# A change to a kernel

A Trainium2 kernel in Tile for eight cores. Each change is traced through the code before it is run; then its result is given, and at the end why.

## The inputs

From the reference program:

~~~python
D_MODEL = 1024
BATCH = 1
SEQ = 256
DEPTH = 1
ATT_HEAD_DIM = 128
ATT_HEADS = 8
ATT_WIDTH = ATT_HEADS * ATT_HEAD_DIM
MOBA_BLOCK = 256
MOBA_TOPK = 3
MOBA_QCHUNK = 64
REL_BUCKETS = 32
REL_MAX_DIST = 2048
MLSTM_HEADS = 4
MLSTM_WIDTH = D_MODEL
MLSTM_HEAD_DIM = MLSTM_WIDTH // MLSTM_HEADS
MLSTM_CHUNK = 64
QKV_BLOCK = 4
CONV_WIDTH = 4
MIX_WIDTH = ATT_WIDTH + MLSTM_WIDTH
IN_COLS = 4 * ATT_WIDTH + 2 * MLSTM_WIDTH
RMS_EPS = 1e-6
LN_EPS = 1e-5
kernel_name = "hymba_moba_mlstm_sandwich"
_first_inputs = setup_float32
_narrow_inputs = setup_float32
~~~

The reference program's inputs, by name, type and shape, before any split over the cores:

~~~text
x: bfloat16 [1, 256, 1024]
rel_bias: bfloat16 [32, 8]
g_pre: bfloat16 [1, 1024]
g_post: bfloat16 [1, 1024]
w_in: bfloat16 [1, 1024, 6144]
conv_w: bfloat16 [1, 4, 1024]
conv_b: bfloat16 [1, 1024]
wq_m: bfloat16 [1, 256, 4, 4]
wk_m: bfloat16 [1, 256, 4, 4]
wv_m: bfloat16 [1, 256, 4, 4]
w_if: bfloat16 [1, 3072, 8]
b_if: bfloat16 [1, 8]
mh_norm: bfloat16 [1, 1024]
skip: bfloat16 [1, 1024]
w_out: bfloat16 [1, 2048, 1024]
~~~

## The kernel

This version passes the check below.

~~~python
import math
import ml_dtypes
import numpy as np
from concourse import bass, mybir
F32 = mybir.dt.float32
BF = mybir.dt.bfloat16
ALU = mybir.AluOpType
ACT = mybir.ActivationFunctionType
AX = mybir.AxisListType
G = [list(range(8))]
NEG = -1.0e30
def input_shard_spec():
    eight = ("core_a", "core_b", "hbm")
    four = ("core_a", "core_b")
    return {
        "rel_bias": (None, eight),
        "g_post": (None, eight),
        "conv_w": (None, None, four),
        "conv_b": (None, four),
        "wq_m": (None, four, None, None),
        "wk_m": (None, four, None, None),
        "wv_m": (None, four, None, None),
        "mh_norm": (None, eight),
        "skip": (None, eight),
        "w_out": (None, None, eight),
    }
def _bucket(n):
    if n < 16:
        return n
    v = np.float32(math.log(2048 / 16))
    large = 16 + int(np.float32(np.log(np.float32(n) / np.float32(16))) / v * np.float32(16))
    return min(large, 31)
def _const_main():
    p = np.arange(128)
    ident = np.eye(128)
    J = np.eye(128)[::-1]
    U = (p[:, None] <= p[None, :]).astype(np.float64)
    ones = np.ones((128, 128))
    bd = (p[:, None] // 4 == np.arange(32)[None, :]).astype(np.float64)
    return np.concatenate([ident, J, U, ones, U, bd], axis=1).astype(ml_dtypes.bfloat16)
def _const_rows():
    rep = [(np.arange(64)[:, None] == 32 * b + (np.arange(128) // 4)[None, :]).astype(np.float64) for b in range(2)]
    oh = np.zeros((64, 384))
    for u in range(384):
        if u <= 255:
            oh[_bucket(255 - u), u] = 1.0
        else:
            oh[32, u] = 1.0
    return np.concatenate(rep + [oh], axis=1).astype(ml_dtypes.bfloat16)
def _const_sel():
    t = np.zeros((8, 128, 2))
    for c in range(8):
        t[c, :, c % 2] = 1.0
    return t.astype(ml_dtypes.bfloat16)
def kernel(tc, ins, outs):
    nc = tc.nc
    out = outs[0]
    cm_d = nc.inline_tensor(_const_main(), name="cmain")
    cr_d = nc.inline_tensor(_const_rows(), name="crows")
    cs_d = nc.inline_tensor(_const_sel(), name="csel")
    wdr = nc.dram_tensor("wdr", [1, 384], BF)
    V, S, T, P, Q = nc.vector, nc.scalar, nc.tensor, nc.gpsimd, nc.sync
    ET = mybir.EngineType
    BSET = "natural_log_exp_and_others"
    with (tc.sbuf_pool(name="sb", bufs=1) as sb, tc.psum_pool(name="ps", bufs=1) as ps,
          tc.manual_schedule(engines={ET.PE, ET.Activation, ET.DVE, ET.Pool, ET.SP})):
        def st(shape, dt=BF, name=None):
            return sb.tile(shape, dt, name=name)
        def pt(name, bank, dt=F32):
            return ps.tile([128, 512 if dt == F32 else 1024], dt, name=name, tag=f"bank{bank}")
        x = st([128, 2, 1024], name="x")
        cm = st([128, 672], name="cm")
        ident = st([128, 128], name="ident")
        rows = st([16, 128], name="rows")
        cbc = st([128, 2], name="cbc")
        skc = st([128, 1], name="skc")
        wqkv = st([128, 3, 2, 4], name="wqkv")
        cr = st([64, 640], name="cr")
        relw = st([33, 1], name="relw")
        bif = st([128, 8], name="bif")
        mh = st([128, 128], name="mh")
        gp = st([128, 128], name="gp")
        wxm = [st([128, 4, 256], name=f"wxm{a}") for a in range(2)]
        wifr = st([64, 3, 32], name="wifr")
        sel = st([128, 2], name="sel")
        wo = [st([128, 8, 128], name=f"wo{a}") for a in range(2)]
        hk = st([128, 256], name="hk")
        rg = st([128, 8, 4], F32, name="rg")
        ya_all = st([128, 8, 256], name="ya_all")
        ym_all = [st([128, 8, 128], name=f"ym_all{i}") for i in range(2)]
        fin = [st([128, 8, 128], name=f"fin{i}") for i in range(2)]
        fss = [st([128, 8, 1], F32, name=f"fss{i}") for i in range(2)]
        sgt = st([128, 8, 2, 2], F32, name="sgt")
        ya = st([128, 256], name="ya")
        ym = [st([128, 128], name=f"ym{i}") for i in range(2)]
        yo = [st([128, 128], name=f"yo{i}") for i in range(2)]
        yss = [st([128, 1], F32, name=f"yss{i}") for i in range(2)]
        epsr = st([128, 1], F32, name="epsr")
        lneps = st([128, 1], F32, name="lneps")
        mhalf = st([128, 2], F32, name="mhalf")
        zeros = st([128, 128], F32, name="zeros")
        c25 = st([128, 1], F32, name="c25")
        c80 = st([128, 1], F32, name="c80")
        onef = st([1, 1], F32, name="onef")
        xm = st([128, 2, 260], name="xm")
        vt = st([128, 2, 257], name="vt")
        warm = st([128, 256], name="warm")
        id0 = st([128, 128], name="id0")
        J, U, U1, U1U, bd = (
            cm[:, 128:256], cm[:, 256:384], cm[:, 256:512], cm[:, 256:640], cm[:, 640:672])
        onesb = cm[:, 384:512]
        wj = {n: st([128, 8, 128], name="wj_" + n) for n in "zgqkv"}
        xs = ins["x"][0].rearrange("(a p) d -> p a d", p=128)
        Q.dma_start(out=x[:, 0, :], in_=xs[:, 0, :])
        P.dma_start(out=x[:, 1, :], in_=xs[:, 1, :])
        S.dma_start(out=rows[0:8, :], in_=ins["g_pre"][0].rearrange("(k c) -> k c", c=128))
        S.dma_start(out=rows[8:16, :], in_=ins["conv_w"][0].rearrange("j (b c) -> (j b) c", c=128))
        S.preload_act_table(ACT.Silu)
        V.memset(warm[:], 0.0)
        V.memset(relw[:], NEG)
        V.memset(id0[:], 1.0)
        V.memset(epsr[:], 1e-6)
        V.memset(lneps[:], math.log(1e-5))
        V.memset(mhalf[:], -0.5)
        V.memset(c25[:], 25.0)
        V.memset(c80[:], 80.0)
        V.memset(zeros[:], 0.0)
        V.memset(onef[:], 1.0)
        V.memset(xm[:, :, 0:3], 0.0)
        V.memset(vt[:, :, 256:257], 1.0)
        P.dma_start(out=cr[:], in_=cr_d[:, :])
        def load_qkv(a):
            P.dma_start(out=wqkv[:, a, :, :],
                        in_=ins[("wq_m", "wk_m", "wv_m")[a]][0].rearrange("(b n) i o -> (n i) b o", b=2))
        load_qkv(0)
        load_qkv(1)
        P.affine_select(out=ident[:], in_=id0[:], pattern=[[1, 128]], base=0, channel_multiplier=-1,
                        compare_op=ALU.is_equal, fill=0.0)
        Q.dma_start(out=relw[0:32, :], in_=ins["rel_bias"][:, :])
        pid = Q.partition_id()
        win = ins["w_in"][0].rearrange("(kt p) c -> p kt c", p=128)
        for a in range(2):
            Q.dma_start(out=wxm[a][:], in_=win[:, 4 * a:4 * a + 4, bass.ds(4096 + (pid // 2) * 256, 256)])
        def load_w(n, j, lo=0, hi=8):
            Q.dma_start(out=wj[n][:, lo:hi, :], in_=win[:, lo:hi, bass.ds(1024 * j + pid * 128, 128)])
        load_w("z", 5)
        wif_d = ins["w_if"][0].rearrange("(a h m o) g -> m a h (o g)", a=3, h=4, m=64)
        Q.dma_start(out=wifr[:], in_=wif_d[:, :, bass.ds(pid // 2, 1), :].rearrange("m a h w -> m (a h) w"))
        load_w("q", 0)
        with tc.collective(replica_groups=G, shared_outs=[rg[:], ya_all[:], ym_all[0][:], ym_all[1][:], fin[0][:],
                                                          fin[1][:], fss[0][:], fss[1][:]], sems=8) as cc:
            def bcast(dst, src, k, **kw):
                inc = cc.remote_dma_broadcast_einops(dst[:], src, remote_sem=cc.sems[k], **kw)
                return lambda: cc.wait_inc(cc.sems[k], inc, acquire=[dst[:]])
            pwarm = pt("pwarm", 0)
            def dummy(n, w=256):
                for _ in range(n):
                    T.matmul(pwarm[:, 0:w], lhsT=warm[:, 0:128], rhs=warm[:, 0:w], start=True, stop=True)
            dummy(15)
            pcols = pt("pcols", 5, BF)
            T.transpose(pcols[:, 0:16], rows[:], ident[0:16, 0:16])
            pw = pt("pw", 3)
            T.matmul(pw[0:1, 0:384], lhsT=relw[:], rhs=cr[0:33, 256:640], start=True, stop=True)
            dummy(3)
            cols = st([128, 16], F32, name="cols")
            ss = st([128, 4], F32, name="ss")
            junk = st([128, 2, 512], name="junk")
            junk2 = st([128, 2, 512], name="junk2")
            r = st([128, 2], F32, name="r")
            dr = st([128, 2, 128], name="dr")
            sst = st([128, 2], F32, name="sst")
            for i in range(2):
                S.activation(junk[:, i, :], x[:, i, 0:512], ACT.Square, scale=1.0 / 32, accum_out=ss[:, 2 * i:2 * i + 1])
                V.scalar_tensor_tensor(junk2[:, i, :], x[:, i, 512:1024], 1.0 / 1024, x[:, i, 512:1024],
                                       op0=ALU.mult, op1=ALU.mult, accum_out=ss[:, 2 * i + 1:2 * i + 2])
                V.scalar_tensor_tensor(sst[:, i:i + 1], ss[:, 2 * i:2 * i + 1], 1e-6, ss[:, 2 * i + 1:2 * i + 2],
                                       op0=ALU.add, op1=ALU.add)
                P.tensor_tensor(r[:, i:i + 1], sst[:, i:i + 1], mhalf[:, 0:1], op=ALU.pow)
            V.tensor_copy(cols[:], pcols[:, 0:16])
            wrow = st([1, 384], name="wrow")
            S.copy(wrow[:], pw[0:1, 0:384])
            Q.dma_start(out=wdr[:, :], in_=wrow[:])
            Q.dma_start(out=sel[:], in_=cs_d[bass.ds(pid, 1), :, :].rearrange("c p s -> p (c s)"))
            Q.dma_start(out=cbc[:], in_=ins["conv_b"][0].rearrange("(b c) -> c b", c=128))
            Q.dma_start(out=bif[:], in_=ins["b_if"][0:1, :].to_broadcast([128, 8]))
            Q.dma_start(out=cm[:], in_=cm_d[:, :])
            load_w("k", 1)
            for a in range(2):
                load_w("v", 2, 4 * a, 4 * a + 4)
            Q.dma_start(out=hk[:], in_=bass.AP(wdr[:, :].tensor, 0, [[1, 128], [1, 256]]))
            hT = st([128, 8, 256], name="hT")
            hp = [[pt("hA0", 1), pt("hB0", 2)], [pt("hA1", 4), pt("hB1", 6), pt("hC1", 7)]]
            place = [{k: (k // 4, k % 4) for k in range(8)},
                     {k: (0, k) if k < 4 else ((k - 2) // 2, k % 2) for k in range(8)}]
            for i in range(2):
                V.tensor_scalar(dr[:, i, :], ident[:], r[:, i:i + 1], None, op0=ALU.mult)
                for k in range(8):
                    b_, c_ = place[i][k]
                    T.matmul(hp[i][b_][:, c_ * 128:(c_ + 1) * 128], lhsT=x[:, i, k * 128:(k + 1) * 128],
                             rhs=dr[:, i, :], start=True, stop=True)
            for i in range(2):
                V.tensor_tensor(hT[:, 0:4, i * 128:(i + 1) * 128], hp[i][0][:].rearrange("p (k t) -> p k t", k=4),
                                cols[:, 0:4].unsqueeze(2).to_broadcast([128, 4, 128]), op=ALU.mult)
                for k in (4, 5, 6, 7) if i == 0 else (4, 5):
                    b_, c_ = place[i][k]
                    S.activation(hT[:, k, i * 128:(i + 1) * 128], hp[i][b_][:, c_ * 128:(c_ + 1) * 128], ACT.Copy,
                                 scale=cols[:, k:k + 1])
            V.tensor_tensor(hT[:, 6:8, 128:256], hp[1][2][:, 0:256].rearrange("p (k t) -> p k t", k=2),
                            cols[:, 6:8].unsqueeze(2).to_broadcast([128, 2, 128]), op=ALU.mult)
            load_qkv(2)
            cdiag = st([128, 8, 128], name="cdiag")
            for b in range(2):
                P.tensor_tensor(
                    cdiag[:, 4 * b:4 * b + 4, :], ident[:].unsqueeze(1).to_broadcast([128, 4, 128]),
                    cols[:, 8 + b:16:2].unsqueeze(2).to_broadcast([128, 4, 128]), op=ALU.mult)
            P.dma_start(out=skc[:], in_=ins["skip"][0].rearrange("(b c) -> c b", c=128))
            pxm = [pt("pxm0", 3), pt("pxm1", 1)]
            for i in range(2):
                for b in range(2):
                    for k in range(8):
                        T.matmul(pxm[b][:, i * 128:(i + 1) * 128], lhsT=wxm[k // 4][:, k % 4, b * 128:(b + 1) * 128],
                                 rhs=hT[:, k, i * 128:(i + 1) * 128], start=(k == 0), stop=(k == 7))
            V.tensor_copy(xm[:, 0, 3:259], pxm[0][:, 0:256])
            S.copy(xm[:, 1, 3:259], pxm[1][:, 0:256])
            wqs = st([128, 3, 2, 4], F32, name="wqs")
            V.tensor_scalar(wqs[:], wqkv[:], 0.5, None, op0=ALU.mult)
            psm = pt("psm", 5)
            for b in range(2):
                T.matmul(psm[:, b * 96:(b + 1) * 96], lhsT=cr[0:64, b * 128:(b + 1) * 128],
                         rhs=wifr[:].rearrange("n a w -> n (a w)"), start=True, stop=True)
            nws = st([128, 2], F32, name="nws")
            nwb = st([128, 2], name="nwb")
            V.tensor_reduce(nws[:], wqkv[:, 2, :, :], AX.X, ALU.add)
            V.tensor_scalar(nwb[:], nws[:], -1.0 / 256, None, op0=ALU.mult)
            def proj(n, p_, lo=0, hi=8):
                for k in range(lo, hi):
                    T.matmul(p_[:, 0:256], lhsT=wj[n][:, k, :], rhs=hT[:, k, :], start=(k == 0), stop=(k == 7))
                return p_
            pz = pt("pz", 6)
            proj("z", pz, 0, 4)
            wfq = st([128, 2, 8, 2, 4], F32, name="wfq")
            wfv = st([128, 2, 8, 4], F32, name="wfv")
            for a in range(3):
                V.tensor_tensor(
                    wfq[:, :, :, a, :] if a < 2 else wfv[:],
                    psm[:, 0:192].rearrange("p (b a o g) -> p a b g o", b=2, a=3, o=4)[:, a],
                    wqs[:, a, :, :].unsqueeze(2).to_broadcast([128, 2, 8, 4]), op=ALU.mult)
            wgb = st([128, 2, 2, 8], F32, name="wg")
            wgbb = st([128, 2, 2, 8], name="wgb")
            V.tensor_reduce(wgb[:, 0, :, :].rearrange("p b g -> p (b g)"),
                            wfq[:].rearrange("p b g a o -> p (b g) (a o)"), AX.X, ALU.add)
            V.tensor_reduce(wgb[:, 1, :, :].rearrange("p b g -> p (b g)"), wfv[:].rearrange("p b g o -> p (b g) o"),
                            AX.X, ALU.add)
            V.tensor_copy(wgbb[:], wgb[:])
            bias8 = st([128, 8], F32, name="bias8")
            V.tensor_scalar(bias8[:], bif[:], 0.125, None, op0=ALU.mult)
            pcv = [pt("pcv0", 2), pt("pcv1", 4)]
            for b in range(2):
                for j in range(4):
                    T.matmul(pcv[b][:, 0:256], lhsT=cdiag[:, 4 * b + j, :], rhs=xm[:, b, j:j + 256],
                             start=(j == 0), stop=(j == 3))
            xc = st([128, 2, 256], name="xc")
            for b in range(2):
                S.activation(xc[:, b, :], pcv[b][:, 0:256], ACT.Silu, bias=cbc[:, b:b + 1])
            ws = st([128, 2, 4], name="ws")
            wbd = st([128, 8, 32, 4], name="wbd")
            V.tensor_scalar(ws[:], wqkv[:, 1, :, :], 1.0 / 16, None, op0=ALU.mult)
            mk = st([128, 128], F32, name="mk")
            V.tensor_scalar(mk[:], U, -300.0, 300.0, op0=ALU.mult, op1=ALU.add)
            def bdiag(e, k, src):
                e.tensor_tensor(wbd[:, k, :, :], bd.unsqueeze(2).to_broadcast([128, 32, 4]),
                                src.unsqueeze(1).to_broadcast([128, 32, 4]), op=ALU.mult)
            for k, src in ((0, wqkv[:, 0, 0, :]), (1, wqkv[:, 0, 1, :]), (2, ws[:, 0, :]), (3, ws[:, 1, :])):
                bdiag(V, k, src)
            W = lambda k: wbd[:, k, :, :].rearrange("p n o -> p (n o)")
            wsv = st([128, 2, 2, 4], name="wsv")
            for b in range(2):
                for hf in range(2):
                    q_ = (b + hf) % 2
                    P.tensor_tensor(wsv[:, b, hf, :], wqkv[:, 2, b, :], sel[:, q_:q_ + 1].to_broadcast([128, 4]), op=ALU.mult)
                    bdiag(P, 4 + 2 * b + hf, wsv[:, b, hf, :])
            pg = psm[:, 256:272]
            for i in range(2):
                for b in range(2):
                    T.matmul(pg[:, i * 8:(i + 1) * 8], lhsT=xm[:, b, 3 + i * 128:3 + (i + 1) * 128],
                             rhs=wgbb[:, 1, b, :], start=(i == 0 and b == 0), stop=False)
            proj("z", pz, 4, 8)
            for b in range(2):
                for i in range(2):
                    T.matmul(pg[:, i * 8:(i + 1) * 8], lhsT=xc[:, b, i * 128:(i + 1) * 128],
                             rhs=wgbb[:, 0, b, :], start=False, stop=(i == 1 and b == 1))
            for i in range(2):
                V.tensor_tensor(
                    sgt[:, :, :, i].rearrange("p (h d) f -> p h d f", d=2),
                    pg[:, i * 8:(i + 1) * 8].rearrange("p (f h) -> p h f", f=2).unsqueeze(2).to_broadcast([128, 4, 2, 2]),
                    bias8[:].rearrange("p (f h) -> p h f", f=2).unsqueeze(2).to_broadcast([128, 4, 2, 2]), op=ALU.add)
            V.memset(wj["g"][0:1, 0, 0:1], 0.0)
            wait_g = bcast(rg, sgt[:].rearrange("p s f i -> p s (f i)"), 0, rearrange="R p S f -> S p R f")
            load_w("g", 3)
            for a in range(2):
                Q.dma_start(out=wo[a][:], in_=ins["w_out"][0].rearrange("(a j k) n -> a k j n", a=2, k=128)[a])
            Q.dma_start(out=mh[:], in_=ins["mh_norm"][0:1, :].to_broadcast([128, 128]))
            Q.dma_start(out=gp[:], in_=ins["g_post"][0:1, :].to_broadcast([128, 128]))
            sz = st([128, 256], name="sz")
            S.activation(sz[:], pz[:, 0:256], ACT.Silu)
            S.preload_act_table_set(BSET)
            csk = st([128, 2], name="csk")
            dsk = st([128, 2, 128], name="dsk")
            P.tensor_tensor(csk[:], sel[:], skc[:, 0:1].to_broadcast([128, 2]), op=ALU.mult)
            for b in range(2):
                P.tensor_tensor(dsk[:, b, :], ident[:], csk[:, b:b + 1].to_broadcast([128, 128]), op=ALU.mult)
            pq, pk = pt("pqm", 3), pt("pkm", 1)
            for b in range(2):
                T.matmul(pq[:, b * 256:(b + 1) * 256], lhsT=W(b), rhs=xc[:, b, :], start=True, stop=True)
            for b in range(2):
                T.matmul(pk[:, b * 256:(b + 1) * 256], lhsT=W(2 + b), rhs=xc[:, b, :], start=True, stop=True)
            qm = st([128, 2, 256], name="qm")
            km = st([128, 2, 256], name="km")
            V.tensor_copy(qm[:].rearrange("p b t -> p (b t)"), pq[:])
            V.tensor_copy(km[:].rearrange("p b t -> p (b t)"), pk[:])
            pqa = proj("q", pt("pqa", 6))
            qa = st([128, 256], name="qa")
            ka = st([128, 256], name="ka")
            va = st([128, 2, 128], name="va")
            gmx = st([128, 256], F32, name="gmx")
            ge = st([128, 256], F32, name="ge")
            gs = st([128, 256], name="gs")
            sg = st([128, 256], name="sg")
            S.mul(qa[:], pqa[:, 0:256], 128 ** -0.5)
            pv = [pt("pv0", 7), pt("pv1", 1)]
            nvm = st([128, 2], F32, name="nvm")
            def v_mlstm(i):
                for b in range(2):
                    xi = xm[:, b, 3 + i * 128:3 + (i + 1) * 128]
                    T.matmul(pv[i][:, 0:256], lhsT=xi,
                             rhs=wbd[:, 4 + 2 * b:6 + 2 * b, :, :].rearrange("p h n o -> p (h n o)"),
                             start=(b == 0), stop=(b == 1))
                for b in range(2):
                    T.matmul(pv[i][:, 256:257], lhsT=xm[:, b, 3 + i * 128:3 + (i + 1) * 128], rhs=nwb[:, b:b + 1],
                             start=(b == 0), stop=(b == 1))
            def v_evac(i):
                S.copy(nvm[:, i:i + 1], pv[i][:, 256:257])
                S.activation(vt[:, i, 0:256], pv[i][:, 0:256], ACT.Identity, bias=nvm[:, i:i + 1])
            v_mlstm(0)
            v_mlstm(1)
            pka = pt("pka", 6)
            proj("k", pka, 0, 4)
            wait_g()
            vv = st([128, 4], F32, name="vv")
            nlf = st([128, 2], F32, name="nlf")
            an = st([128, 2], F32, name="an")
            ee = st([128, 2], F32, name="ee")
            ll = st([128, 2], F32, name="ll")
            hi = st([128, 4], name="hi")
            lo = st([128, 4], name="lo")
            M = st([128, 256], F32, name="M")
            ac = st([128, 2], F32, name="ac")
            nF = st([128, 2], F32, name="nF")
            E = st([128, 256], F32, name="E")
            D = st([128, 384], name="D")
            Wm = st([128, 384], name="Wm")
            nm = st([128, 2], F32, name="nm")
            em = st([128, 2], F32, name="em")
            V.tensor_reduce(vv[:], rg[:].rearrange("p r f -> p f r"), AX.X, ALU.add)
            V.scalar_tensor_tensor(an[:], vv[:, 2:4], -1.0, vv[:, 2:4], op0=ALU.mult, op1=ALU.min)
            S.activation(ee[:], an[:], ACT.Exp)
            S.activation(ll[:], ee[:], ACT.Ln, bias=1.0)
            v_evac(0)
            v_evac(1)
            V.tensor_copy(hi[:, 0:2], vv[:, 0:2])
            V.tensor_tensor(lo[:, 0:2], vv[:, 0:2], hi[:, 0:2], op=ALU.subtract)
            for o_ in (hi[:, 2:4], nlf[:]):
                V.scalar_tensor_tensor(o_, vv[:, 2:4], 0.0, ll[:], op0=ALU.min, op1=ALU.subtract, reverse1=True)
            V.tensor_tensor(lo[:, 2:4], nlf[:], hi[:, 2:4], op=ALU.subtract)
            pab = [pt("pab0", 4), pt("pab1", 3)]
            bc = lambda t_, c: t_[:, c:c + 1].to_broadcast([128, 128])
            for i in range(2):
                for t_ in (hi, lo):
                    T.matmul(pab[i][:, 0:128], lhsT=bc(t_, i), rhs=ident[:], start=(t_ is hi), stop=False)
            for t_ in (hi, lo):
                T.matmul(pab[0][:, 0:128], lhsT=bc(t_, 2), rhs=U, start=False, stop=(t_ is lo))
            pf = psm[:, 288:290]
            for t_ in (hi, lo):
                T.matmul(pf[:, 0:2], lhsT=U, rhs=t_[:, 2:4], start=(t_ is hi), stop=False)
            for t_ in (hi, lo):
                T.matmul(pf[:, 1:2], lhsT=onesb, rhs=t_[:, 2:3], start=False, stop=(t_ is lo))
            for t_ in (hi, lo):
                T.matmul(pab[1][:, 0:128], lhsT=bc(t_, 2), rhs=onesb, start=False, stop=False)
                T.matmul(pab[1][:, 0:128], lhsT=bc(t_, 3), rhs=U, start=False, stop=(t_ is lo))
            psc = pt("psc", 2)
            for b in range(2):
                T.matmul(psc[:, 0:256], lhsT=km[:, b, 0:128], rhs=qm[:, b, :], start=(b == 0), stop=(b == 1))
            for b in range(2):
                T.matmul(psc[:, 256:384], lhsT=km[:, b, 128:256], rhs=qm[:, b, 128:256], start=(b == 0), stop=(b == 1))
            proj("k", pka, 4, 8)
            pmc = psm[:, 304:306]
            V.tensor_tensor_scan(M[:, 0:128], pab[0][:, 0:128], zeros[:], 0.0, op0=ALU.max, op1=ALU.max)
            V.tensor_tensor(ac[:], vv[:, 0:2], pf[:, 0:2], op=ALU.add)
            V.scalar_tensor_tensor(E[:, 0:128], M[:, 0:128], ac[:, 0:1], mk[:], op0=ALU.subtract, op1=ALU.max)
            S.activation(D[:, 0:128], E[:, 0:128], ACT.Exp, scale=-1.0)
            S.copy(ka[:], pka[:, 0:256])
            V.tensor_copy(nF[:], pf[:, 0:2])
            V.tensor_tensor_scan(M[:, 128:256], pab[1][:, 0:128], zeros[:], M[:, 127:128], op0=ALU.max, op1=ALU.max)
            V.tensor_tensor(Wm[:, 0:128], psc[:, 0:128], D[:, 0:128], op=ALU.mult)
            V.scalar_tensor_tensor(E[:, 128:256], M[:, 128:256], ac[:, 1:2], mk[:], op0=ALU.subtract, op1=ALU.max)
            S.activation(D[:, 128:256], M[:, 128:256], ACT.Exp, scale=-1.0, bias=ac[:, 0:1])
            S.activation(D[:, 256:384], E[:, 128:256], ACT.Exp, scale=-1.0)
            def m_col(i):
                T.matmul(pmc[:, i:i + 1], lhsT=M[0:1, i * 128:(i + 1) * 128], rhs=onef[:], start=True, stop=True)
            def em_col(i):
                c = slice(i, i + 1)
                V.scalar_tensor_tensor(nm[:, c], pmc[:, c], nF[:, c], c25[:], op0=ALU.subtract, op1=ALU.min, reverse0=True)
                S.activation(em[:, c], nm[:, c], ACT.Exp, scale=2.0, bias=lneps[:])
            pn = [pt("pn0", 4), pt("pn1", 2)]
            pa_ = pt("pa", 6)
            pa = [pa_[:, 0:128], pa_[:, 128:384]]
            pva = pt("pva", 3)
            nmx = st([128, 2], F32, name="nmx")
            sme = st([128, 2], F32, name="sme")
            rse = st([128, 2], F32, name="rse")
            pr = st([128, 2, 256], name="pr")
            dse = st([128, 2, 128], name="dse")
            prT = st([128, 384], name="prT")
            dq = st([128, 2], F32, name="dq")
            sq = st([128, 2], F32, name="sq")
            vd = st([128, 2], F32, name="vd")
            lv = st([128, 2], F32, name="lv")
            f = st([128, 2], F32, name="f")
            jn = st([128, 256], name="jn")
            hn = st([128, 2, 128], name="hn")
            df = st([128, 2, 128], name="df")
            wait_m = [None, None]
            def skip_mm(i):
                for b in range(2):
                    T.matmul(phT[i][:, 0:128], lhsT=dsk[:, b, :], rhs=xc[:, b, i * 128:(i + 1) * 128],
                             start=(b == 0), stop=False)
            def attn_scores(i):
                n = 128 * (i + 1)
                T.matmul(pa[i], lhsT=qa[:, i * 128:(i + 1) * 128], rhs=ka[:, 0:n], start=True, stop=False)
                T.matmul(pa[i], lhsT=J, rhs=hk[:, 256 - n:256], start=False, stop=True)
            def v_proj(i):
                for k in range(8):
                    T.matmul(pva[:, i * 128:(i + 1) * 128], lhsT=hT[:, k, i * 128:(i + 1) * 128], rhs=wj["v"][:, k, :],
                             start=(k == 0), stop=(k == 7))
            def attn_max(i):
                V.tensor_reduce(nmx[:, i:i + 1], pa[i], AX.X, ALU.max, negate=True)
            def attn_exp(i):
                n = 128 * (i + 1)
                S.activation(pr[:, i, 0:n], pa[i], ACT.Exp, bias=nmx[:, i:i + 1], accum_out=sme[:, i:i + 1])
            def ln_stats(i):
                c = slice(i, i + 1)
                S.activation(dq[:, c], pn[i][:, 256:257], ACT.Square, scale=math.sqrt(1e-5))
                S.activation(jn[:], pn[i][:, 0:256], ACT.Square, scale=1.0 / 16, accum_out=sq[:, c])
            def ln_mid(i):
                c = slice(i, i + 1)
                V.scalar_tensor_tensor(vd[:, c], dq[:, c], em[:, c], sq[:, c], op0=ALU.max, op1=ALU.add)
                S.activation(lv[:, c], vd[:, c], ACT.Ln)
                S.activation(f[:, c], lv[:, c], ACT.Exp, scale=-0.5)
                V.tensor_tensor(hn[:, i, :], pn[i][:, 0:128], mh[:], op=ALU.mult)
            def ln_end(i):
                V.tensor_scalar(df[:, i, :], ident[:], f[:, i:i + 1], None, op0=ALU.mult)
                T.matmul(phT[i][:, 0:128], lhsT=hn[:, i, :], rhs=df[:, i, :], start=False, stop=True)
                V.tensor_tensor(ym[i][:], phT[i][:, 0:128], sz[:, i * 128:(i + 1) * 128], op=ALU.mult)
                wait_m[i] = bcast(ym_all[i], ym[i][:], 2 + i, repeat="R p f -> S p R f")
            phT = [pt("phT0", 1), pt("phT1", 5)]
            m_col(0)
            skip_mm(0)
            T.matmul(pn[0][:, 0:257], lhsT=Wm[:, 0:128], rhs=vt[:, 0, :], start=True, stop=True)
            attn_scores(0)
            attn_scores(1)
            m_col(1)
            pgp = pt("pgp", 0)
            proj("g", pgp, 0, 4)
            em_col(0)
            V.tensor_tensor(Wm[:, 128:384], psc[:, 128:384], D[:, 128:384], op=ALU.mult)
            em_col(1)
            ln_stats(0)
            T.matmul(pn[1][:, 0:257], lhsT=Wm[:, 128:256], rhs=vt[:, 0, :], start=True, stop=False)
            T.matmul(pn[1][:, 0:257], lhsT=Wm[:, 256:384], rhs=vt[:, 1, :], start=False, stop=True)
            proj("g", pgp, 4, 8)
            skip_mm(1)
            v_proj(0)
            ln_mid(0)
            attn_max(0)
            attn_exp(0)
            ln_stats(1)
            ln_end(0)
            attn_max(1)
            v_proj(1)
            ln_mid(1)
            S.activation(gmx[:], pgp[:, 0:256], ACT.Relu, bias=c80[:])
            attn_exp(1)
            ln_end(1)
            S.activation(ge[:], gmx[:], ACT.Exp, scale=-1.0, bias=c80[:])
            S.activation(ge[:], ge[:], ACT.Ln, bias=1.0)
            V.reciprocal(rse[:], sme[:])
            V.tensor_tensor(dse[:], ident[:].unsqueeze(1).to_broadcast([128, 2, 128]),
                            rse[:].unsqueeze(2).to_broadcast([128, 2, 128]), op=ALU.mult)
            ppt = pt("ppt", 7)
            T.matmul(ppt[:, 0:128], lhsT=pr[:, 0, 0:128], rhs=dse[:, 0, :], start=True, stop=True)
            T.matmul(ppt[:, 128:256], lhsT=pr[:, 1, 0:128], rhs=dse[:, 1, :], start=True, stop=True)
            T.matmul(ppt[:, 256:384], lhsT=pr[:, 1, 128:256], rhs=dse[:, 1, :], start=True, stop=True)
            S.activation(gs[:], ge[:], ACT.Exp, scale=-1.0)
            S.copy(va[:].rearrange("p i d -> p (i d)"), pva[:, 0:256])
            V.tensor_copy(prT[:], ppt[:, 0:384])
            V.tensor_tensor(sg[:], gs[:], pgp[:, 0:256], op=ALU.mult)
            po = pt("po", 1)
            T.matmul(po[:, 0:256], lhsT=va[:, 0, :], rhs=prT[:, 0:256], start=True, stop=False)
            T.matmul(po[:, 128:256], lhsT=va[:, 1, :], rhs=prT[:, 256:384], start=False, stop=True)
            V.tensor_tensor(ya[:], po[:, 0:256], sg[:], op=ALU.mult)
            wait_a = bcast(ya_all, ya[:], 1, repeat="R p f -> S p R f")
            pwarm = pt("pwarm2", 0)
            dummy(12)
            py = [pt("py0", 3), pt("py1", 7)]
            jk3 = st([128, 2, 128], name="jk3")
            wait_f = [None, None]
            wait_s = [None, None]
            wait_a()
            for i in range(2):
                for j in range(8):
                    T.matmul(py[i][:, 0:128], lhsT=ya_all[:, j, i * 128:(i + 1) * 128], rhs=wo[0][:, j, :],
                             start=(j == 0), stop=False)
            for i in range(2):
                wait_m[i]()
                for j in range(8):
                    T.matmul(py[i][:, 0:128], lhsT=ym_all[i][:, j, :], rhs=wo[1][:, j, :], start=False, stop=(j == 7))
                S.activation(jk3[:, i, :], py[i][:, 0:128], ACT.Square, accum_out=yss[i][:])
                wait_s[i] = bcast(fss[i], yss[i][:], 6 + i, repeat="R p f -> S p R f")
                V.tensor_tensor(yo[i][:], py[i][:, 0:128], gp[:], op=ALU.mult)
                wait_f[i] = bcast(fin[i], yo[i][:], 4 + i, repeat="R p f -> S p R f")
            s2 = st([128, 2], F32, name="s2")
            l2 = st([128, 2], F32, name="l2")
            rr = st([128, 2], F32, name="rr")
            ot = st([128, 2, 1024], name="ot")
            os_ = out[0].rearrange("(a p) d -> p a d", p=128)
            tmp = st([128, 2, 512], name="tmp")
            n3 = lambda a: a.rearrange("p (r n) -> p r n", n=128)
            def rstd(i):
                wait_s[i]()
                V.tensor_reduce(s2[:, i:i + 1], fss[i][:, :, 0], AX.X, ALU.add)
                S.activation(l2[:, i:i + 1], s2[:, i:i + 1], ACT.Ln, scale=1.0 / 1024, bias=epsr[:])
                S.activation(rr[:, i:i + 1], l2[:, i:i + 1], ACT.Exp, scale=-0.5)
            def finish(i):
                wait_f[i]()
                V.scalar_tensor_tensor(n3(ot[:, i, 0:512]), fin[i][:, 0:4, :], rr[:, i:i + 1], n3(x[:, i, 0:512]),
                                       op0=ALU.mult, op1=ALU.add)
                Q.dma_start(out=os_[:, i, 0:512], in_=ot[:, i, 0:512])
                S.activation(n3(tmp[:, i, :]), fin[i][:, 4:8, :], ACT.Copy, scale=rr[:, i:i + 1])
                if i == 0:
                    rstd(1)
                V.tensor_tensor(ot[:, i, 512:1024], tmp[:, i, :], x[:, i, 512:1024], op=ALU.add)
                Q.dma_start(out=os_[:, i, 512:1024], in_=ot[:, i, 512:1024])
            rstd(0)
            finish(0)
            finish(1)
~~~

## The check

Each version is built for the chip and then run in the instruction-level simulator with its race detector on. The run must end, and the outputs must be finite and agree with the reference within bounds. A version can fail by a data race, a semaphore race, a deadlock, NaN or inf, wrong values, a read of memory that it has not written, or a refusal by the build. The simulator fills memory that was never written with NaN and refuses most reads of bytes that still belong to an earlier tile. Tile gives a tile its slot at its first write; tiles of one tag take their slots in the order in which the code first writes them, while other ready work may be reordered; a deadlock over slots is found when the kernel is built. The race detector takes semaphore waits and drains, with what follows from them, as order. Queue order serves between TensorE's matmuls and transposes, except in the row-tile case below; on another engine it does not order a compute instruction's write after an earlier compute instruction's read, whatever the distance. It also counts as data races, when nothing orders them, two engines on one PSUM bank and 32-partition quadrant, reads included; two matmuls from different row tiles of one tiling mode into one bank and quadrant; and two Pool instructions in which different Q7 cores both read or both write the same 16 partitions, the cores being counted from each operand's start partition. A wait on an engine's compute instruction covers its earlier compute instructions. Most reads of SBUF or PSUM bytes last written under another tensor's name are refused, padding included.

## Change 1, to the kernel above

~~~diff
--- before.py
+++ after.py
@@ -86,12 +86,12 @@
         wo = [st([128, 8, 128], name=f"wo{a}") for a in range(2)]
         hk = st([128, 256], name="hk")
         rg = st([128, 8, 4], F32, name="rg")
-        ya_all = st([128, 8, 256], name="ya_all")
+        ya_all = [st([128, 8, 128], name=f"ya_all{i}") for i in range(2)]
         ym_all = [st([128, 8, 128], name=f"ym_all{i}") for i in range(2)]
         fin = [st([128, 8, 128], name=f"fin{i}") for i in range(2)]
         fss = [st([128, 8, 1], F32, name=f"fss{i}") for i in range(2)]
         sgt = st([128, 8, 2, 2], F32, name="sgt")
-        ya = st([128, 256], name="ya")
+        ya = [st([128, 128], name=f"ya{i}") for i in range(2)]
         ym = [st([128, 128], name=f"ym{i}") for i in range(2)]
         yo = [st([128, 128], name=f"yo{i}") for i in range(2)]
         yss = [st([128, 1], F32, name=f"yss{i}") for i in range(2)]
@@ -147,8 +147,8 @@
         wif_d = ins["w_if"][0].rearrange("(a h m o) g -> m a h (o g)", a=3, h=4, m=64)
         Q.dma_start(out=wifr[:], in_=wif_d[:, :, bass.ds(pid // 2, 1), :].rearrange("m a h w -> m (a h) w"))
         load_w("q", 0)
-        with tc.collective(replica_groups=G, shared_outs=[rg[:], ya_all[:], ym_all[0][:], ym_all[1][:], fin[0][:],
-                                                          fin[1][:], fss[0][:], fss[1][:]], sems=8) as cc:
+        with tc.collective(replica_groups=G, shared_outs=[rg[:], ya_all[0][:], ya_all[1][:], ym_all[0][:], ym_all[1][:], fin[0][:],
+                                                          fin[1][:], fss[0][:], fss[1][:]], sems=9) as cc:
             def bcast(dst, src, k, **kw):
                 inc = cc.remote_dma_broadcast_einops(dst[:], src, remote_sem=cc.sems[k], **kw)
                 return lambda: cc.wait_inc(cc.sems[k], inc, acquire=[dst[:]])
@@ -407,10 +407,11 @@
             S.activation(D[:, 256:384], E[:, 128:256], ACT.Exp, scale=-1.0)
             def m_col(i):
                 T.matmul(pmc[:, i:i + 1], lhsT=M[0:1, i * 128:(i + 1) * 128], rhs=onef[:], start=True, stop=True)
-            def em_col(i):
+            def nm_col(i):
                 c = slice(i, i + 1)
                 V.scalar_tensor_tensor(nm[:, c], pmc[:, c], nF[:, c], c25[:], op0=ALU.subtract, op1=ALU.min, reverse0=True)
-                S.activation(em[:, c], nm[:, c], ACT.Exp, scale=2.0, bias=lneps[:])
+            def em_col(i):
+                S.activation(em[:, i:i + 1], nm[:, i:i + 1], ACT.Exp, scale=2.0, bias=lneps[:])
             pn = [pt("pn0", 4), pt("pn1", 2)]
             pa_ = pt("pa", 6)
             pa = [pa_[:, 0:128], pa_[:, 128:384]]
@@ -464,33 +465,35 @@
                 wait_m[i] = bcast(ym_all[i], ym[i][:], 2 + i, repeat="R p f -> S p R f")
             phT = [pt("phT0", 1), pt("phT1", 5)]
             m_col(0)
+            nm_col(0)
             skip_mm(0)
             T.matmul(pn[0][:, 0:257], lhsT=Wm[:, 0:128], rhs=vt[:, 0, :], start=True, stop=True)
+            m_col(1)
+            ln_stats(0)
+            em_col(0)
+            V.tensor_tensor(Wm[:, 128:384], psc[:, 128:384], D[:, 128:384], op=ALU.mult)
+            nm_col(1)
+            em_col(1)
             attn_scores(0)
             attn_scores(1)
-            m_col(1)
             pgp = pt("pgp", 0)
-            proj("g", pgp, 0, 4)
-            em_col(0)
-            V.tensor_tensor(Wm[:, 128:384], psc[:, 128:384], D[:, 128:384], op=ALU.mult)
-            em_col(1)
-            ln_stats(0)
+            proj("g", pgp, 0, 3)
             T.matmul(pn[1][:, 0:257], lhsT=Wm[:, 128:256], rhs=vt[:, 0, :], start=True, stop=False)
             T.matmul(pn[1][:, 0:257], lhsT=Wm[:, 256:384], rhs=vt[:, 1, :], start=False, stop=True)
-            proj("g", pgp, 4, 8)
             skip_mm(1)
+            ln_mid(0)
+            ln_stats(1)
+            attn_max(0)
+            attn_max(1)
+            attn_exp(0)
+            proj("g", pgp, 3, 8)
+            ln_end(0)
+            ln_mid(1)
+            attn_exp(1)
             v_proj(0)
-            ln_mid(0)
-            attn_max(0)
-            attn_exp(0)
-            ln_stats(1)
-            ln_end(0)
-            attn_max(1)
+            ln_end(1)
             v_proj(1)
-            ln_mid(1)
             S.activation(gmx[:], pgp[:, 0:256], ACT.Relu, bias=c80[:])
-            attn_exp(1)
-            ln_end(1)
             S.activation(ge[:], gmx[:], ACT.Exp, scale=-1.0, bias=c80[:])
             S.activation(ge[:], ge[:], ACT.Ln, bias=1.0)
             V.reciprocal(rse[:], sme[:])
@@ -501,29 +504,33 @@
             T.matmul(ppt[:, 128:256], lhsT=pr[:, 1, 0:128], rhs=dse[:, 1, :], start=True, stop=True)
             T.matmul(ppt[:, 256:384], lhsT=pr[:, 1, 128:256], rhs=dse[:, 1, :], start=True, stop=True)
             S.activation(gs[:], ge[:], ACT.Exp, scale=-1.0)
-            S.copy(va[:].rearrange("p i d -> p (i d)"), pva[:, 0:256])
+            V.tensor_copy(va[:].rearrange("p i d -> p (i d)"), pva[:, 0:256])
             V.tensor_copy(prT[:], ppt[:, 0:384])
             V.tensor_tensor(sg[:], gs[:], pgp[:, 0:256], op=ALU.mult)
-            po = pt("po", 1)
-            T.matmul(po[:, 0:256], lhsT=va[:, 0, :], rhs=prT[:, 0:256], start=True, stop=False)
-            T.matmul(po[:, 128:256], lhsT=va[:, 1, :], rhs=prT[:, 256:384], start=False, stop=True)
-            V.tensor_tensor(ya[:], po[:, 0:256], sg[:], op=ALU.mult)
-            wait_a = bcast(ya_all, ya[:], 1, repeat="R p f -> S p R f")
-            pwarm = pt("pwarm2", 0)
-            dummy(12)
+            po = [pt("po0", 1), pt("po1", 6)]
+            T.matmul(po[0][:, 0:128], lhsT=va[:, 0, :], rhs=prT[:, 0:128], start=True, stop=True)
+            T.matmul(po[1][:, 0:128], lhsT=va[:, 0, :], rhs=prT[:, 128:256], start=True, stop=False)
+            T.matmul(po[1][:, 0:128], lhsT=va[:, 1, :], rhs=prT[:, 256:384], start=False, stop=True)
+            wait_a = [None, None]
+            for i in range(2):
+                V.tensor_tensor(ya[i][:], po[i][:, 0:128], sg[:, i * 128:(i + 1) * 128], op=ALU.mult)
+                wait_a[i] = bcast(ya_all[i], ya[i][:], (1, 8)[i], repeat="R p f -> S p R f")
             py = [pt("py0", 3), pt("py1", 7)]
             jk3 = st([128, 2, 128], name="jk3")
             wait_f = [None, None]
             wait_s = [None, None]
-            wait_a()
-            for i in range(2):
-                for j in range(8):
-                    T.matmul(py[i][:, 0:128], lhsT=ya_all[:, j, i * 128:(i + 1) * 128], rhs=wo[0][:, j, :],
-                             start=(j == 0), stop=False)
+            pwarm = pt("pwarm2", 0)
+            dummy(10)
             for i in range(2):
                 wait_m[i]()
                 for j in range(8):
-                    T.matmul(py[i][:, 0:128], lhsT=ym_all[i][:, j, :], rhs=wo[1][:, j, :], start=False, stop=(j == 7))
+                    T.matmul(py[i][:, 0:128], lhsT=ym_all[i][:, j, :], rhs=wo[1][:, j, :], start=(j == 0), stop=False)
+                dummy(6)
+            dummy(4)
+            for i in range(2):
+                wait_a[i]()
+                for j in range(8):
+                    T.matmul(py[i][:, 0:128], lhsT=ya_all[i][:, j, :], rhs=wo[0][:, j, :], start=False, stop=(j == 7))
                 S.activation(jk3[:, i, :], py[i][:, 0:128], ACT.Square, accum_out=yss[i][:])
                 wait_s[i] = bcast(fss[i], yss[i][:], 6 + i, repeat="R p f -> S p R f")
                 V.tensor_tensor(yo[i][:], py[i][:, 0:128], gp[:], op=ALU.mult)
~~~

### Trace

**Step 1. Hunks in order.**
- Tiles: `ya_all` becomes two `[128, 8, 128]` tiles and `ya` two `[128, 128]` tiles. SBUF only.
- Collective: `shared_outs` lists both halves, and `sems=8` becomes `sems=9`.
- `em_col` splits into `nm_col` (Vector, reads `pmc` in bank 5) and `em_col` (Scalar, SBUF only).
- Middle section: `m_col`, `nm_col`, `ln_stats`, `em_col`, the `Wm[:, 128:384]` product, `attn_*`, `proj("g")`, `v_proj` and `ln_*` are reordered. `proj("g")` splits 0–3 and 3–8. Banks 0–6.
- Tail: the `va` copy moves from Scalar to Vector. `po` becomes `po0` (bank 1) and `po1` (bank 6). There are two broadcasts on semaphores 1 and 8. The ym matmuls now open `py` and the ya matmuls close it. Dummies become 10, 6, 6, 4.

**Step 2. Space and shapes.** `ya_all` was 8·256·2 = 4096 bytes per partition and is now 2·2048. `ya` was 512 and is now 2·256. There is no growth. `dst[:]` and `src` in `bcast(ya_all[i], ya[i][:], ...)` are `[128, 8, 128]` and `[128, 128]`, the shapes of the ym broadcasts with the same `repeat="R p f -> S p R f"`. Every remaining use of `ya`, `ya_all` and `wait_a` is indexed, so no old name is left behind.

**Step 3. Semaphores.** Does any index collide or run out of range? Uses are rg 0, ya 1 and 8, ym `2 + i` = 2, 3, fin `4 + i` = 4, 5, and fss `6 + i` = 6, 7. That is nine distinct indices, 0 to 8, under `sems=9`. Each carries one broadcast and one `wait_inc`, so no increment of one stream can satisfy another's wait. The Trainium skill's DMA page asks for one semaphore per in-flight slot, and this layout gives it. A builder cap below nine is not visible in the printed lines. The skill's overview counts 256 hardware semaphores per core.

**Step 4. Bank 5: `psm`, then `phT1`.** Program order is `m_col(0)`, `nm_col(0)`, `skip_mm(0)`, the pn0 matmul, `m_col(1)`, ..., `nm_col(1)`, ..., `skip_mm(1)`. Can `m_col(1)` write bank 5 while Vector reads `pmc[:, 0:1]`? Both accesses are to one tensor, `psm`, and two-engine pairs in one bank are serialised, so `m_col(1)` waits for `nm_col(0)`. Does its `start=True` harm column 0? It clears bits and not data, and column 0 is already consumed. `nF` and `ac` copied `pf` earlier. The first write of `phT1` is `skip_mm(1)`, and the last reader of `psm` is `nm_col(1)`, traced before it. The slot frees without a cycle.

**Step 5. Bank 2: `psc`, then `pn1`.** The last `psc` reader is `V.tensor_tensor(Wm[:, 128:384], psc[:, 128:384], ...)`. It now precedes `attn_scores`, and the first `pn[1]` matmul comes later. That product writes columns 128:384 of `Wm`, while the pn0 matmul reads 0:128, so the bytes are disjoint. The pn1 matmuls read 128:256 and 256:384 after the product.

**Step 6. The mLSTM chain.** `ln_stats(0)` reads `pn[0]` after its matmul. `em_col(0)` needs `nm[:, 0]`, and `em_col(1)` needs `nm[:, 1]`, which needs `m_col(1)` on TensorE after pn0. Could engines block each other? Vector runs `nm_col(0)`, the product, `nm_col(1)`. Scalar runs `ln_stats(0)`, `em_col(0)`, `em_col(1)`. TensorE runs `m_col(0)`, `skip_mm(0)`, pn0, `m_col(1)`. Each dependency points to an earlier traced line, so in-order queues cannot form a cycle. `ln_mid(0)` finds `dq`, `em` and `sq` column 0 written, and `ln_mid(1)` follows `ln_stats(1)` and `em_col(1)`. `jn` is rewritten by `ln_stats(1)` on the same tile, which is a tracked write-after-write.

**Step 7. Open groups.** `phT[0]` (bank 1) is opened by `skip_mm(0)` and closed in `ln_end(0)`. Between them TensorE touches banks 4, 5, 6, 0, 2 and no bank 1, so the bits stay set. `phT[1]` opens in `skip_mm(1)`, and no bank 5 matmul follows before `ln_end(1)`, since `m_col(1)` stands ahead of it. `pgp` runs k = 0, 1, 2, then k = 3 to 7, with `start` only at 0 and `stop` at 7; the work between goes to banks 2 and 5. `v_proj(0)` finishes before `v_proj(1)` starts in bank 3, so the second clear costs nothing.

**Step 8. Bank 6: `pa_`, then `po1`.** Readers of `pa_` in order are `attn_max(0)`, `attn_max(1)`, `attn_exp(0)`, `attn_exp(1)`. Vector and Scalar on one tensor's bank are serialised. `attn_exp(i)` reads `nmx[:, i]` after its maximum. `po1` is first written after `ppt`, and the last `pa_` access is `attn_exp(1)`, traced well before. The first `po0` write (bank 1) follows `ln_end(0)`, whose Vector product last reads `phT[0]`.

**Step 9. Values of `po`.** `ppt` holds query 0 by key 0 in 0:128, query 1 by key 0 in 128:256, and query 1 by key 1 in 256:384. `po[0]` uses the first with `va[:, 0]`. `po[1]` starts with the second and accumulates the third with `va[:, 1]`. These are the old sums, in two banks. Multiplying by `sg[:, i*128:(i+1)*128]` selects the same tokens.

**Step 10. The `va` copy.** Vector reads fp32 from PSUM and writes bf16 to SBUF, a legal direction with one PSUM input. On Vector it stands after `dse`. Its source is complete after `v_proj(1)`, which TensorE queues after the `ln_end(1)` matmul; that matmul waits for `df` on Vector, earlier still. No cycle arises. `py0` takes bank 3 after this copy, and `py1` takes bank 7 after `V.tensor_copy(prT...)`.

**Step 11. `py` groups and dummies.** For i = 0: ym at j = 0 has `start=True`, j = 1 to 7 add, then `dummy(6)` writes bank 0. i = 1 does the same in bank 7. Then ya matmuls use `start=False`, with `stop` at j = 7. No other first matmul enters banks 3 or 7 between, so the sum is ym plus ya, each against its own `wo` half. `pwarm2` is first written after `sg` and `gmx` read `pgp`. `dummy` looks up the rebound name `pwarm`, so it writes the live tile.

**Step 12. Waits across cores.** Could `wait_m` block something the peers need? Both ya broadcasts are traced before any `wait_m[i]()`, and depend only on local work and `wait_g`. `wait_a[i]()` precedes every read of `ya_all[i]`, with that tile in `acquire`. The stats and fin broadcasts of half 0 lie before `wait_a[1]()`, whose senders have already issued. No circular wait appears. The engine that holds `wait_inc` is not printed.

**Step 13. Weighing.** No fault was followed to a failure. The riskiest new access is the read of `ya_all[1]` fed by the ninth semaphore; `wait_a[i]()` before its matmuls and `sems=9` close it. The next is `po1` in bank 6, closed by `attn_exp(1)` preceding its first write. The residue is an unseen builder limit on semaphores or broadcasts. The forecast is a pass.

Verdict before the run: it passes the check (chance of passing: 88 in 100).

### Result

The version passed the check.

## Why change 1 passed

A near version read memory that it had not written, or went out of bounds:

~~~text
concourse.bass_interp.WorkerFailure: Worker process crashed during simulation: 1 (exit code 1), 2 (exit code 1), 3 (exit code 1), 4 (exit code 1), 5 (exit code 1), 6 (exit code 1), 7 (exit code 1), 8 (exit code 1)
Worker 1 raised RuntimeError: Attempt to read data for psum tensor pn0_505 (id: 24) accessed memory that's potentially conflicting with
- hA1_240 (line 70, id: 6)
(The other workers' errors are in this exception's `raised`, and on stderr.)
~~~

From that version to this one:

~~~diff
--- before.py
+++ after.py
@@ -408,10 +408,9 @@
             def m_col(i):
                 T.matmul(pmc[:, i:i + 1], lhsT=M[0:1, i * 128:(i + 1) * 128], rhs=onef[:], start=True, stop=True)
-            def em_col(i):
+            def nm_col(i):
                 c = slice(i, i + 1)
                 V.scalar_tensor_tensor(nm[:, c], pmc[:, c], nF[:, c], c25[:], op0=ALU.subtract, op1=ALU.min, reverse0=True)
-                if i == 0:
-                    ln_stats(0)
-                S.activation(em[:, c], nm[:, c], ACT.Exp, scale=2.0, bias=lneps[:])
+            def em_col(i):
+                S.activation(em[:, i:i + 1], nm[:, i:i + 1], ACT.Exp, scale=2.0, bias=lneps[:])
             pn = [pt("pn0", 4), pt("pn1", 2)]
             pa_ = pt("pa", 6)
@@ -467,9 +466,12 @@
             phT = [pt("phT0", 1), pt("phT1", 5)]
             m_col(0)
-            em_col(0)
+            nm_col(0)
             skip_mm(0)
             T.matmul(pn[0][:, 0:257], lhsT=Wm[:, 0:128], rhs=vt[:, 0, :], start=True, stop=True)
             m_col(1)
+            ln_stats(0)
+            em_col(0)
             V.tensor_tensor(Wm[:, 128:384], psc[:, 128:384], D[:, 128:384], op=ALU.mult)
+            nm_col(1)
             em_col(1)
             attn_scores(0)
~~~

The place that broke in the near version is `ln_stats(0)`. Its first instruction reads `pn[0][:, 256:257]`, and bank 4 holds `pn0` only once `T.matmul(pn[0][:, 0:257], lhsT=Wm[:, 0:128], ...)` has written it.

In the near version `em_col(0)` stood before that matmul, and under `if i == 0:` it called `ln_stats(0)`. The read was traced ahead of the tile's only write, so no dependency could be drawn from that write.

The message names `pn0_505` as the tensor read and `hA1_240` as the conflict. Bank 4 belonged in turn to `hA1`, `pcv1`, `pab0` and `pn0`. `pcv1` wrote only columns 0:256 and `pab0` only 0:128, so column 256 was last written under `hA1`. That points to the `dq` read as the likely instruction, which the message does not print.

This version takes `ln_stats(0)` out of `em_col` and places it after the matmul. Of what `em_col(0)` did there, only `nm_col(0)`, which reads `pmc`, `nF` and `c25`, is left ahead. The kernel before change 1 was protected the same way, with `ln_stats(0)` below the `pn[0]` matmul.

The deciding rule is the check's: most reads of bytes that still belong to an earlier tile are refused.

The trace in hindsight. Step 6 decided it with "`ln_stats(0)` reads `pn[0]` after its matmul", though in a single clause and without following bank 4 from `pab0` to `pn0`.

The recounted figures hold: 4096 bytes against 2·2048, nine semaphore indices 0 to 8, and `pgp` over k = 0 to 2 and 3 to 7.

Step 12 left open which engine holds `wait_inc`, and so wrongly supposed that one does. By default the call executes nothing and holds no engine; later uses of the acquired buffers wait. The pass settles the doubt in steps 3 and 13 about a builder limit below nine semaphores. It settles nothing about the chip.

To carry over. When a helper that mixes several engines' work is split or moved earlier, check for every PSUM tile it reads, including through nested calls, that the first write of that tile is still traced ahead of the call.
